# A change to a kernel

A Trainium2 kernel in raw Bass. Each change is traced through the code before it is run; then its result is given, and at the end why.

## The inputs

From the reference program:

~~~python
D_MODEL = 1024
BATCH = 1
SEQ = 512
DEPTH = 1
GRID_W = 64
CTX_LEN = 256
DN_HEADS = 4
DN_DK = 128
DN_DV = 128
DN_QK = DN_HEADS * DN_DK
DN_WIDTH = DN_HEADS * DN_DV
DN_CONV_DIM = 2 * DN_QK + DN_WIDTH
SHORT_CONV = 7
CHUNK = 64
CF_CH = 512
CF_K = 31
D_MIX = DN_WIDTH + CF_CH
OFF_Z = DN_CONV_DIM
OFF_BA = OFF_Z + DN_WIDTH
OFF_CF = OFF_BA + 4 * DN_HEADS
D_IN = OFF_CF + 2 * CF_CH
N_EXPERTS = 64
TOP_K = 6
N_GROUPS = 8
TOPK_GROUPS = 4
D_EXPERT = 256
D_SHARED = 256
ROUTED_SCALE = 2.5
MOE_BLOCK = 128
EPS = 1e-6
DEPTH_2 = 2
HEAD_DIM = 64
D_MIX_2 = D_MODEL
N_GH = 4
GROUP_W = N_GH * HEAD_DIM
IDX_HEADS = 8
IDX_DIM = 64
TOPK_MAX = 256
RET_THETA = 10000.0
GLA_DK = HEAD_DIM // 2
GLA_RANK = 16
GLA_TAU = 16.0
DIFF_DK = HEAD_DIM // 2
ROPE_THETA = 500000.0
ROPE_FRAC = 4
D_FF = 4 * D_MODEL
Q_BLOCK = 128
NEG_INF = -1e30
IN_COLS = sum(IN_SPLITS)
_drawn_inputs = setup_inputs
def setup_inputs(seed=0):
    out = dict(first_inputs(seed))
    for name, value in second_inputs(seed + 1).items():
        if name != "x":
            out[name + "_2"] = value
    return out
def setup_inputs(seed=0):
    import zlib
    import numpy as np
    out = dict(_drawn_inputs(seed))
    spreads = {}
    factors = {'c_ctx': 3.892,
     'dn_norm_g': 2.672,
     'cf_ln_g': 2.974,
     'cf_ln_b': 3.465,
     'attn_pre_g_2': 2.794,
     'attn_post_g_2': 5.723,
     'mlp_pre_g_2': 5.631,
     'mlp_post_g_2': 5.83,
     'gla_ba_2': 5.307,
     'lam_q1_2': 5.341,
     'lam_k1_2': 4.022,
     'lam_q2_2': 8.0,
     'lam_k2_2': 6.051,
     'head_norm_g_2': 5.362}
    for name, (base, spread) in spreads.items():
        noise = np.random.default_rng([zlib.crc32(name.encode()), seed]).standard_normal(out[name].shape)
        drawn = base * np.exp(spread * noise) if base else spread * noise
        out[name] = jnp.asarray(drawn.astype(out[name].dtype))
    for name, factor in factors.items():
        out[name] = (out[name] * factor).astype(out[name].dtype)
    return out
~~~

## The kernel

This version passes the check below. Parts that the changes do not touch are left out, as marked.

~~~python
from contextlib import ExitStack
import math
import numpy as np
import concourse.bass as bass
from concourse import mybir
F32 = mybir.dt.float32
I32 = mybir.dt.int32
U32 = mybir.dt.uint32
ACT = mybir.ActivationFunctionType
ALU = mybir.AluOpType
AX = mybir.AxisListType
P = 128
T = 512
NT = T // P
D = 1024
# ... lines 16 to 30 left out
        self.sem = nc.alloc_semaphore(name)
        ctx.sems.append(self.sem)
        self.n = self.base = 0
    def up(self, by=1):
        self.n += by
        return by
# ... lines 37 to 42 left out
        self.nc, self.banks, self.ident = nc, banks, ident
# ... lines 44 to 56 left out
class Modulation:
    HALF = 256
    def __init__(self, nc, ctx, name, jobs, slots, acc, rows, bank, ones, out):
        self.nc, self.slots, self.acc, self.rows = nc, slots, acc, rows
        self.bank, self.ones, self.out = bank, ones, out
        self.halves = [(w.rearrange("(k p) n -> p k n", p=P)[:, :, c:c + self.HALF], cond)
                       for w, cond in jobs for c in range(0, w.shape[1], self.HALF)]
        self.tiles = len(self.halves) // 2
        self.loaded = [Signal(ctx, nc, f"{name}_loaded{r}") for r in range(len(slots))]
        self.step, self.scaled, self.reduced, self.copied = (
            Signal(ctx, nc, f"{name}_{s}") for s in ("step", "scaled", "reduced", "copied"))
# ... lines 68 to 130 left out
class RowModulation:
    COLS, GROUPS = 512, 4
    def __init__(self, nc, ctx, name, jobs, slots, rows, out):
        self.nc, self.slots, self.rows, self.out = nc, slots, rows, out
# ... lines 135 to 185 left out
AK_ID, AK_TRI, AK_BLK, AK_HALF, AK_ONE, AK_EYE = (n * P for n in (0, 1, 3, 4, 6, 7))
# ... lines 187 to 191 left out
    same = i[:, None] // 64 == i[None] // 64
# ... lines 193 to 205 left out
        blk, half = i >> (l + 1), (i >> l) & 1
# ... lines 207 to 210 left out
def mixers(nc, X, x_in, c, ctx_in, c_ctx, w_mod, b_mod, g_mix, w_in, w_out, conv_w, a_log, dt_bias, norm_g,
           cf_w, cf_b, cf_ln_g, cf_ln_b, c_2, mod_w_2, mod_later, consts):
    pe_, act_, dve_, pool_ = nc.tensor, nc.scalar, nc.vector, nc.gpsimd
    with Scope(nc) as ctx:
        def sb(name, cols, parts=P, dt=F32):
            return ctx.enter_context(nc.sbuf_tensor(f"{name}_a", [parts, cols], dt))
        def sig(name):
            return Signal(ctx, nc, f"{name}_a")
# ... lines 219 to 221 left out
        ring = sb("ring", 2 * 4096)
        K = sb("consts", AK_COLS)
# ... lines 224 to 229 left out
        GB = sb("gateb", D)
        GBB = sb("gate_bias", D)
        VR, VC = SQ, sb("vcols", 2 * P)
        MC = sb("modcols", 32)
        S = sb("small", 512)
        NG, LG, LB = sb("norm_g", P), sb("ln_g", 512), sb("ln_b", 512)
        PS = ctx.enter_context(nc.psum_tensor("ps_a", [P, 8, 512], F32))
# ... lines 237 to 239 left out
        x3 = part(X, 0, NT * D, a=NT)
# ... lines 241 to 252 left out
        ident, ones = part(K, AK_ID, P), part(K, AK_ONE, P)
# ... lines 254 to 262 left out
        own_v, own_a, own_g = sig("dve"), sig("act"), sig("pool")
# ... lines 264 to 268 left out
        def cols(w, a, b):
# ... lines 270 to 276 left out
        before = [max([m for m in range(n) if slot_of[m] == slot_of[n]], default=None) for n in range(len(tiles))]
# ... lines 278 to 680 left out
        scaled = arena(D)
# ... lines 682 to 693 left out
        def rows(c):
# ... lines 695 to 1003 left out
        def out_dve(s, n):
            dve_.wait_ge(o_mm.sem, 2 * (s - NCT) + n + 1)
            for d in range(2):
                c, t = chunk(d, n), TILE_AT[d][s]
                x = o3[rows(c), t - NCT, :]
                if (t, c) in visited:
                    dve_.wait_ge(o_ev.sem, o_ev.n)
                    dve_.tensor_tensor(x, x, PS[rows(c), OB, :], ALU.add).then_inc(o_ev.sem, o_ev.up())
                else:
                    visited.add((t, c))
                    dve_.tensor_copy(x, PS[rows(c), OB, :]).then_inc(o_ev.sem, o_ev.up())
# ... lines 1015 to 1117 left out
        def heads_dve():
# ... lines 1119 to 1128 left out
            for t in range(NT):
                for half in range(2):
# ... lines 1131 to 1136 left out
                    dve_.tensor_tensor(x3[:, t, c_], x3[:, t, c_], tmp, ALU.add).then_inc(w_fin.sem, w_fin.up())
        def heads_out_act(k):
            turn = cturn_h if k >= 4 else dturn_h
            b = turn.bank(act_)
            act_.activation(heT[:, k, :], b, ACT.Copy).then_inc(turn.copied.sem, turn.copied.up())
# ... lines 1142 to 1179 left out
        block = ctx.enter_context(nc.Block())
        @block.sync
        def _(sp):
            loads_sp(sp)
            for n in range(len(tiles)):
# ... lines 1185 to 1193 left out
                if before[n] is not None and n < len(tiles) - 2:
                    sp.wait_ge(w_used.sem, before[n] + 1)
# ... lines 1196 to 1262 left out
NE, GROUPS, KEEP, TOP6 = 64, 8, 4, 6
DE = 256
ROUTED = 2.5
N_BIG, LOOPED, UNROLL, N_EARLY = 16, 2, 2, 3
EMPTY = 65536
N_PAIR = (NE - N_BIG) // 2
N_OVER = 32
N_STATIC = N_PAIR + N_BIG - LOOPED
FIRST_OVER = N_PAIR + N_BIG
NBLK = FIRST_OVER + N_OVER
W_SLOTS, RING_IO = 4, 3
BK_ID, BK_STRICT, BK_ONES, BK_TOK, BK_IOTA = 0, P, 2 * P, 3 * P, 3 * P + NT
# ... lines 1275 to 1279 left out
def moe_constants():
# ... lines 1281 to 1291 left out
    first = np.maximum(N_EARLY - np.arange(NE), 0) * 1024.0
    c[0, BK_EARLY:BK_EARLY + NE] = first
    c[0:NE, BK_FIRST] = first
    for t in range(NT):
        c[:, BK_DEST + t * TOP6:BK_DEST + (t + 1) * TOP6] = (t * P + i[:, None]) * 8 + np.arange(TOP6)[None] - EMPTY
    return c
def moe(nc, X, mod, b_mod, g_ffn, router_w, router_bias, w_gate, w_up, w_down, s_gate, s_up, s_down,
# ... lines 1299 to 1305 stand in the diff
        def sig(name):
            return Signal(ctx, nc, f"{name}_m")
        HT = sb("hT", KD * T)
        SH = sb("shared", NT * D)
        W = sb("w", 3 * 6144)
        GY = sb("rows_io", 2 * RING_IO * D)
        GA, YB = GY[:, 0:RING_IO * D], GY[:, RING_IO * D:2 * RING_IO * D]
        GT = sb("gatheredT", 2 * D)
        SAS = sb("shared_act", 2 * D)
        K = sb("consts", BK_COLS)
        VR, VC, MC = sb("vrows", P), sb("vcols", 64), sb("modcols", 16)
        S = sb("small", 64)
# ... lines 1318 to 1320 left out
        R = [sb(f"route{i}", NT * NE) for i in range(7)]
        R4 = sb("eights", NT * 64)
        SL = sb("slots", NT * 8)
# ... lines 1324 to 1331 stand in the diff
        OR, M2 = sb("order", NE), sb("rank_rows", 3 * NE + N_OVER + 1)
        JK = sb("junk", 2 * NE)
        RS = sb("spread_rows", 3 * NE)
        GB = sb("gateb", D)
        GF = sb("gfinal", D)
        PS = ctx.enter_context(nc.psum_tensor("ps_m", [P, 8, 512], F32))
        x3 = X[:, :].rearrange("p (t d) -> p t d", t=NT)
        sh3 = SH[:, :].rearrange("p (t d) -> p t d", t=NT)
# ... lines 1340 to 1343 left out
        ident, strict, ones = K[:, BK_ID:BK_ID + P], K[:, BK_STRICT:BK_STRICT + P], K[:, BK_ONES:BK_ONES + P]
        ms, rs = S[:, 0:8], S[:, 8:12]
        minus_half = S[:, 40:44]
        own_v, own_a, own_g = sig("dve"), sig("act"), sig("pool")
# ... lines 1348 to 1357 left out
        def vec_pe():
            pe_.wait_ge(ld_const.sem, 16)
            pe_.wait_ge(ld_vec.sem, 16 * 3)
            pe_.transpose(PS[:, 0, 0:40], VR[0:40, :], ident[0:40, 0:40]).then_inc(vec_turned.sem, vec_turned.up())
# ... lines 1362 to 1368 left out
        def gate_dve():
            dve_.wait_ge(ld_row.sem, 16 * 3)
            dve_.tensor_tensor(GB[:, :], GB[:, :], GT[:, 0:D], ALU.add).then_inc(gb_ready.sem, gb_ready.up())
# ... lines 1372 to 1377 left out
        def norm_act():
            for t in range(2):
                act_.activation(HT[:, t * D:(t + 1) * D], x3[:, t, :], ACT.Square, accum_out=ms[:, t:t + 1]).then_inc(sq.sem, sq.up())
            act_.wait_ge(rs_s.sem, 1)
            for t in range(2, NT):
                act_.activation(xn[:, t, :], x3[:, t, :], ACT.Copy, scale=rs[:, t:t + 1]).then_inc(xn_a.sem, xn_a.up())
            act_.wait_ge(mod_cols.sem, 1)
            for k in range(1, KD, 2):
                bank = oturn.bank(act_)
                act_.activation(hT[:, k, :], bank, ACT.Identity, scale=MC[:, 8 + k:9 + k], bias=MC[:, k:k + 1]).then_inc(oturn.copied.sem, oturn.copied.up())
        def rows_act():
            for n in range(2 * NT):
                bank = rturn.bank(act_)
                act_.activation(XN[:, n * 512:(n + 1) * 512], bank, ACT.Copy).then_inc(rturn.copied.sem, rturn.copied.up())
# ... lines 1392 to 1401 left out
        def norm_dve():
            dve_.wait_ge(rs_s.sem, 1)
            for t in range(2):
                dve_.tensor_scalar(xn[:, t, :], x3[:, t, :], rs[:, t:t + 1], None, ALU.mult).then_inc(xn_s.sem, xn_s.up())
# ... lines 1406 to 1420 left out
        ro_mm, ro_e, ro_mask, ro_cnt, ro_pos, ro_rank, ro_order, ro_nob, ro_before, ro_rows, ro_spread, ro_passes, ro_count, ro_hot, ro_tab, ro_table = (
# ... lines 1422 to 1432 left out
        def router_act():
            act_.wait_ge(ro_mm.sem, 1)
            act_.activation(scores, PS[:, 0, 0:NT * NE], ACT.Exp, scale=-1.0).then_inc(ro_e.sem, ro_e.up())
        def router_dve():
# ... lines 1437 to 1453 left out
            for t in range(NT):
# ... lines 1455 to 1465 left out
                V.tensor_reduce(WK[:, t * 8:(t + 1) * 8], u, AX.X, ALU.add).then_inc(own_v.sem, own_v.up())
                V.wait_ge(own_v.sem, own_v.n)
            V.tensor_scalar(WK[:, :], WK[:, :], KEEP - 0.5, NEG, ALU.is_gt, ALU.mult).then_inc(own_v.sem, own_v.up())
# ... lines 1469 to 1483 left out
            V.tensor_scalar(above, above, -1.0, float(TOP6), ALU.mult, ALU.add).then_inc(own_v.sem, own_v.up())
# ... lines 1485 to 1494 left out
        cnt, above_n, ties, rank, big, cap, base, tmp, extra, nob, upto, jump, before = [CB[0:NE, n:n + 1] for n in range(13)]
        order_p = PS[:, 6, 64:64 + NE]
        base_row, cap_row, jump_row = [RS[:, n * NE:(n + 1) * NE].rearrange("p (o e) -> p o e", o=1).to_broadcast([P, NT, NE]) for n in range(3)]
        def ranks_dve():
            V = dve_
            def step():
                V.wait_ge(own_v.sem, own_v.n)
# ... lines 1502 to 1518 left out
            V.tensor_scalar(tmp, rank, 64.0, float(64 * N_BIG + N_PAIR * P), ALU.mult, ALU.add).then_inc(own_v.sem, own_v.up())
# ... lines 1520 to 1525 left out
            V.tensor_scalar(M2[0:NE, 0:NE], ident[0:NE, 0:NE], base, None, ALU.mult).then_inc(own_v.sem, own_v.up())
            V.tensor_scalar(M2[0:NE, NE:2 * NE], ident[0:NE, 0:NE], cap, None, ALU.mult).then_inc(own_v.sem, own_v.up())
            V.wait_ge(ro_before.sem, 1)
            V.tensor_copy(before, PS[0:NE, 6, 0:1]).then_inc(own_v.sem, own_v.up())
            step()
            V.tensor_tensor(upto, before, nob, ALU.add).then_inc(own_v.sem, own_v.up())
            V.scalar_tensor_tensor(jump, before, float(P), tmp, ALU.mult, ALU.subtract).then_inc(own_v.sem, own_v.up())
# ... lines 1533 to 1537 left out
            V.tensor_scalar(M2[0:NE, 2 * NE:3 * NE], ident[0:NE, 0:NE], jump, None, ALU.mult).then_inc(ro_rows.sem, ro_rows.up())
        def slots_dve():
            V = dve_
            def step():
                V.wait_ge(own_v.sem, own_v.n)
# ... lines 1543 to 1546 left out
            V.tensor_copy(S[0:1, 60:61], S[0:1, 40:41]).then_inc(ro_passes.sem, ro_passes.up())
# ... lines 1548 to 1568 left out
            V.tensor_scalar(ADR[:, :], SLI[:, :], 7, None, ALU.logical_shift_right).then_inc(own_v.sem, own_v.up())
# ... lines 1570 to 1575 left out
            for t in range(NT):
                part = R4[:, 32 + t * 8:32 + t * 8 + TOP6].rearrange("p (k o) -> p k o", o=1).to_broadcast([P, TOP6, P])
                lane = iota.rearrange("p (o n) -> p o n", o=1).to_broadcast([P, TOP6, P])
                V.tensor_tensor(hot_part[t], lane, part, ALU.is_equal).then_inc(ro_hot.sem, ro_hot.up())
                for k in range(TOP6):
                    V.tensor_scalar(hot_block[t][k], iota[:, 0:NBLK], R4[:, t * 8 + k:t * 8 + k + 1],
                                    K[:, BK_DEST + t * TOP6 + k:BK_DEST + t * TOP6 + k + 1],
                                    ALU.is_equal, ALU.mult).then_inc(ro_hot.sem, ro_hot.up())
            V.tensor_scalar(CF[0:1, 4:4 + N_OVER], PS[0:1, 7, 3 * NE:3 * NE + N_OVER], float(NE - 1), None, ALU.min).then_inc(own_v.sem, own_v.up())
            V.tensor_scalar(CF[0:1, 0:1], PS[0:1, 7, 3 * NE + N_OVER:3 * NE + N_OVER + 1], float(LOOPED + UNROLL - 1), None, ALU.add).then_inc(own_v.sem, own_v.up())
            step()
            V.tensor_copy(CI[0:1, CI_OVER:CI_OVER + N_OVER], CF[0:1, 4:4 + N_OVER]).then_inc(ro_count.sem, ro_count.up())
            V.tensor_copy(CI[0:1, 0:1], CF[0:1, 0:1]).then_inc(ro_count.sem, ro_count.up())
# ... lines 1589 to 1597 stand in the diff
            V.tensor_tensor(wd, scores, mask, ALU.mult).then_inc(own_v.sem, own_v.up())
            V.wait_ge(own_v.sem, own_v.n)
            V.tensor_reduce(above, v3(wd), AX.X, ALU.add).then_inc(own_v.sem, own_v.up())
# ... lines 1601 to 1607 left out
            for t in range(NT):
                for k in range(TOP6):
                    n = t * TOP6 + k
# ... lines 1611 to 1613 left out
                    V.scalar_tensor_tensor(o, sel[:, t * NE:(t + 1) * NE], SL[:, t * 8 + k:t * 8 + k + 1], wd[:, t * NE:(t + 1) * NE],
                                           ALU.is_equal, ALU.mult, accum_out=WK[:, t * 8 + k:t * 8 + k + 1]).then_inc(own_v.sem, own_v.up())
# ... lines 1616 to 1640 left out
        def table_pe():
            for t in range(NT):
                pe_.wait_ge(ro_hot.sem, (t + 1) * (TOP6 + 1))
# ... lines 1644 to 1646 left out
        sg_mm, sg_silu, sg_a, sd_mm, sd_ev = (sig(n) for n in ("sg_mm", "sg_silu", "sg_a", "sd_mm", "sd_ev"))
# ... lines 1648 to 1657 left out
        def shared_down_pe():
            pe_.wait_ge(sg_a.sem, 2)
            for n in range(2 * NT):
                t, half = n // 2, n % 2
                if n >= 2:
                    pe_.wait_ge(sd_ev.sem, n - 1)
                for c in range(2):
                    mm = pe_.matmul(PS[:, 6 + n % 2, :], sa[:, c, t * P:(t + 1) * P], shd[:, c, half * 512:(half + 1) * 512], start=c == 0, stop=c == 1)
                mm.then_inc(sd_mm.sem, sd_mm.up())
# ... lines 1667 to 1670 left out
        def shared_down_act():
            for n in range(2 * NT):
                act_.wait_ge(sd_mm.sem, n + 1)
                act_.activation(SH[:, n * 512:(n + 1) * 512], PS[:, 6 + n % 2, :], ACT.Copy).then_inc(sd_ev.sem, sd_ev.up())
# ... lines 1675 to 1677 left out
        ga_loaded = [sig(f"ga_loaded{r}") for r in range(RING_IO)]
        ix_set, iy_set = [sig(f"ix_set{r}") for r in range(RING_IO)], [sig(f"iy_set{r}") for r in range(RING_IO)]
        y_stored = [sig(f"y_stored{r}") for r in range(RING_IO)]
# ... lines 1681 to 1686 stand in the diff
            block_of.append(N_PAIR + s)
            experts_of.append([CI_BIG + s])
        rest, bigs = N_STATIC - N_EARLY, N_EARLY
        for s in range(rest):
            if (s + 1) * (rest - N_PAIR) // rest > s * (rest - N_PAIR) // rest:
                block_of.append(N_PAIR + bigs)
                experts_of.append([CI_BIG + bigs])
                bigs += 1
            else:
                pair = N_EARLY + s - bigs
                block_of.append(pair)
                experts_of.append([CI_PAIR + 2 * pair, CI_PAIR + 2 * pair + 1])
        slots_of = []
        for s in range(N_STATIC):
            slots_of.append([(len(loads) + n) % W_SLOTS for n in range(len(experts_of[s]))])
            loads += [(s, column) for column in experts_of[s]]
        n_loads = len(loads)
        static_loads = [sum(1 for j in range(n_loads) if j % W_SLOTS == w) for w in range(W_SLOTS)]
        static_rows = [sum(1 for s in range(N_STATIC) if s % RING_IO == r) for r in range(RING_IO)]
        loop_slot = [n_loads % W_SLOTS, (n_loads - 1) % W_SLOTS]
# ... lines 1707 to 1714 stand in the diff
            eng.wait_ge(ro_count.sem, 2)
            n = eng.value_load(CI[0:1, 0:1], min_val=LOOPED + UNROLL - 1, max_val=LOOPED + UNROLL - 1 + N_OVER)
            return n // UNROLL
        def sp_fetch(sp):
            def fetch_gate_up(e, w):
                for m, src in enumerate((w_gate, w_up)):
                    sp.dma_start(gu_w[w][:, :, m, :], src[bass.ds(e, 1), :, :].rearrange("o (p k) n -> p (o k) n", p=P)).then_inc(w_loaded[w].sem, 16)
            def fetch_down(e, w):
                sp.dma_start(dn_w[w], w_down[bass.ds(e, 1), :, :].rearrange("o (p k) n -> p (o k) n", p=P)).then_inc(dn_loaded[w].sem, 16)
# ... lines 1724 to 1729 left out
        def sp_blocks(sp):
# ... lines 1731 to 1752 left out
            with sp.Fori(0, n) as i:
                for r in range(UNROLL):
                    e = sp.value_load(CI[0:1, bass.ds(i * UNROLL + (CI_OVER - LOOPED + r), 1)], min_val=0, max_val=NE - 1)
                    sp.wait_ge(gu_mm.sem, i * UNROLL + (N_STATIC + r - 1))
                    fetch_gate_up(e, loop_slot[r])
                    sp.wait_ge(dn_done.sem, i * UNROLL + (N_STATIC + r - 1))
                    fetch_down(e, loop_slot[r])
        def pool_blocks():
            def gather(s):
                if s >= RING_IO:
                    pool_.wait_ge(x_mm.sem, s - RING_IO + 1)
# ... lines 1764 to 1775 stand in the diff
                pool_.tensor_copy(IDX[:, g:g + 1], TAB[:, bass.ds(block, 1)]).then_inc(ix_set[g].sem, 1)
                pool_.wait_ge(ix_set[g].sem, times)
                pool_.nop(nofuse=True)
# ... lines 1779 to 1799 stand in the diff
                elif s == N_STATIC - 3:
# ... lines 1801 to 1815 stand in the diff
                pe_.wait_ge(x_ev.sem, 2 * done)
            for half in range(2):
                for k in range(4):
                    mm = pe_.transpose(PS[:, half, k * P:(k + 1) * P], row_k[ring][:, 4 * half + k, :], ident)
            mm.then_inc(x_mm.sem, 1)
        def gate_up_pe(s, slots, landed, done):
            for w, count in zip(slots, landed):
                pe_.wait_ge(w_loaded[w].sem, count * 32)
            pe_.wait_ge(x_ev.sem, 2 * done + 2)
            if s > 0:
                pe_.wait_ge(gu_a.sem, done)
            rows = P // len(slots)
# ... lines 1828 to 1832 left out
        def turn_a_pe(s, done):
            pe_.wait_ge(gu_a.sem, done + 1)
            if s > 0:
                pe_.wait_ge(at_ev.sem, done)
# ... lines 1837 to 1839 left out
        def down_pe(s, slots, landed, done):
            for w, count in zip(slots, landed):
                pe_.wait_ge(dn_loaded[w].sem, count * 16)
            pe_.wait_ge(at_ev.sem, done + 1)
            if s > 0:
                pe_.wait_ge(dn_ev_a.sem, done)
                pe_.wait_ge(dn_ev_v.sem, done)
            rows = P // len(slots)
# ... lines 1848 to 1854 left out
        def pe_blocks():
# ... lines 1856 to 1872 left out
            with pe_.Fori(0, n) as i:
# ... lines 1874 to 1877 left out
                done = i * UNROLL + N_STATIC
                gate_up_pe(N_STATIC, slots_of[N_STATIC], loaded(0, i), done)
                turn(1, i)
                down_pe(N_STATIC + 1, slots_of[N_STATIC + 1], [i + static_loads[loop_slot[1]]], i * UNROLL + (N_STATIC - 1))
                turn_a_pe(N_STATIC, done)
                gate_up_pe(N_STATIC + 1, slots_of[N_STATIC + 1], loaded(1, i), i * UNROLL + (N_STATIC + 1))
                turn(0, i + 1)
                down_pe(N_STATIC, slots_of[N_STATIC], loaded(0, i), done)
                turn_a_pe(N_STATIC + 1, i * UNROLL + (N_STATIC + 1))
            down_pe(N_STATIC + 1, slots_of[N_STATIC + 1], [n + static_loads[loop_slot[1]]], n * UNROLL + (N_STATIC - 1))
            pe_.wait_ge(x_ev.sem, n * (2 * UNROLL) + (2 * N_STATIC + 2))
        def copy_x_act(s, done):
            act_.wait_ge(x_mm.sem, done + 1)
            act_.activation(GT[:, (s % 2) * D:(s % 2) * D + 512], PS[:, 0, :], ACT.Copy).then_inc(x_ev.sem, 1)
# ... lines 1892 to 1905 stand in the diff
                if s + 1 < N_STATIC:
                    copy_x_act(s + 1, s + 1)
                else:
# ... lines 1909 to 1911 left out
                if s >= 1:
                    out(s - 1)
            n = trips(act_)
# ... lines 1915 to 1931 stand in the diff
            dve_.tensor_copy(GT[:, (s % 2) * D + 512:(s % 2) * D + 1024], PS[:, 1, :]).then_inc(x_ev.sem, 1)
        def gated_dve(s, done):
            dve_.wait_ge(gu_silu.sem, done + 1)
# ... lines 1935 to 1951 stand in the diff
                if s + 1 < N_STATIC:
                    copy_x_dve(s + 1, s + 1)
                else:
                    copy_x_dve(N_STATIC, N_STATIC)
                if s >= 1:
                    out(s - 1)
# ... lines 1958 to 2003 stand in the diff
            def scale(t):
# ... lines 2005 to 2041 stand in the diff
        def combine_act():
            for t in range(NT):
                act_.wait_ge(added.sem, t + 1)
                act_.activation(HT[:, t * D:(t + 1) * D], x3[:, t, :], ACT.Square, accum_out=ms[:, t:t + 1]).then_inc(fin_sq.sem, fin_sq.up())
# ... lines 2046 to 2052 left out
        block = ctx.enter_context(nc.Block())
        @block.sync
        def _(sp):
            def cols(w, a, b):
# ... lines 2057 to 2071 left out
            sp.dma_start(h_rows.rearrange("(t p) d -> p t d", p=P), xn).then_inc(rows_stored.sem, rows_stored.up(16))
            sp_blocks(sp)
            combine_sp(sp)
        @block.gpsimd
# ... lines 2076 to 2081 stand in the diff
            final_pool()
        @block.tensor
        def _(pe):
            vec_pe()
# ... lines 2086 to 2093 left out
            shared_pe(0, 1, 4)
            shared_pe(1, 0)
            table_pe()
# ... lines 2097 to 2103 stand in the diff
            router_act()
            rows_act()
            shared_silu_act()
            act_blocks()
            combine_act()
        @block.vector
# ... lines 2110 to 2126 left out
CH = 64
TOPK = min(256, T // 4)
RING = 3
# ... lines 2130 to 2144 left out
K_ID, K_MASK, K_D = 0, P, P + LEVELS * P
# ... lines 2146 to 2154 left out
        blk, half = i >> (l + 1), (i >> l) & 1
# ... lines 2156 to 2160 left out
        same = (q[None] // CH) == (i[:, None] // CH)
# ... lines 2162 to 2165 left out
    for o, half, theta in ((0, 32, 10000.0), (32, 8, 500000.0)):
# ... lines 2167 to 2173 left out
def layers(nc, X, x_out, c_2, positions, mods, next_mod_w, params, consts, first_ring, first_loaded):
    pe_, act_, dve_, pool_ = nc.tensor, nc.scalar, nc.vector, nc.gpsimd
    NL = len(params)
    with Scope(nc) as ctx:
        signals = []
        def sb(name, cols, parts=P, dt=F32):
            return ctx.enter_context(nc.sbuf_tensor(f"{name}_l", [parts, cols], dt))
        def sig(name):
            signals.append(Signal(ctx, nc, f"{name}_l"))
            return signals[-1]
        HT = sb("hT", KD * T)
        AR = sb("arena", PW * NT + 12 * T)
        ring = sb("ring", (RING - 1) * 8 * 512)
        PN = sb("pT_notsel", 4096)
        SM = sb("work", 2048)
        K = sb("consts", K_COLS)
# ... lines 2190 to 2193 left out
        MC = sb("modcols", 32)
        GL = sb("gla", 3 * T)
        S = sb("small", 304)
# ... lines 2197 to 2200 left out
        PS = ctx.enter_context(nc.psum_tensor("ps_l", [P, 8, 512], F32))
        x3 = X[:, :].rearrange("p (t d) -> p t d", t=NT)
# ... lines 2203 to 2213 left out
        ident = K[:, K_ID:K_ID + P]
# ... lines 2215 to 2236 left out
        own_v = own_dve[0]
        def cols(w, a, b):
            return w.rearrange("(k p) n -> p k n", p=P)[:, :, a:b]
        def rows(w, m):
# ... lines 2241 to 2392 left out
        class Normed:
# ... lines 2394 to 2418 left out
            def low_act(self, t):
                act_.wait_ge(mod_cols.sem, mod_cols.at(2))
                act_.wait_ge(self.turned.sem, self.turned.at(2 * t + 1))
                for k in range(4):
                    act_.activation(hT[:, k, t * P:(t + 1) * P], PS[:, 2 * t, k * P:(k + 1) * P], ACT.Identity,
                                    scale=MC[:, self.scale + k:self.scale + k + 1], bias=MC[:, self.shift + k:self.shift + k + 1]).then_inc(self.low.sem, self.low.up())
# ... lines 2425 to 2879 left out
        def gla_start_dve():
            last = b3[:, :, CH - 1:CH]
# ... lines 2882 to 3063 left out
        def next_tiles(l, j):
            done = [sum(next_halves(l, i) for i in range(1, n)) // 2 for n in (j, j + 1)]
            return done[1] - done[0] if j > 1 else done[1]
        def block(l, j):
# ... lines 3068 to 3248 left out
        halves = fT.rearrange("p (a o) t -> p a o t", o=2)
# ... lines 3250 to 3841 left out
def program(nc, a, out, consts_a, consts_b, consts_c):
    with ExitStack() as ctx:
        X = ctx.enter_context(nc.sbuf_tensor("x", [P, NT * D], F32))
# ... lines 3845 to 3873 left out
~~~

## The check

Each version is built for the chip and then run in the instruction-level simulator with its race detector on. The run must end, and the outputs must be finite and agree with the reference within bounds. A version can fail by a data race, a semaphore race, a deadlock, NaN or inf, wrong values, a read of memory that it has not written, or a refusal by the build. The simulator fills memory that was never written with NaN and refuses most reads of bytes that still belong to an earlier tile.

## Change 1, to the kernel above

~~~diff
--- before.py
+++ after.py
@@ -1299,7 +1299,8 @@
         g_final, consts, XN, tile_src, tile_dst, tile_loaded):
     pe_, act_, dve_, pool_ = nc.tensor, nc.scalar, nc.vector, nc.gpsimd
     h_rows = nc.dram_tensor("h_rows", [T, D], F32).ap()
-    y_rows = nc.dram_tensor("y_rows", [T * 8, D], F32).ap()
+    y_sum = nc.dram_tensor("y_sum", [T, D], F32).ap()
+    slot_w = nc.dram_tensor("slot_w", [T * 8, 1], F32).ap()
     with Scope(nc) as ctx:
         def sb(name, cols, parts=P, dt=F32):
             return ctx.enter_context(nc.sbuf_tensor(f"{name}_m", [parts, cols], dt))
@@ -1324,8 +1325,10 @@
         WK = sb("slotw", NT * 8)
         SLI, ADR = sb("sloti", NT * 8, dt=I32), sb("addr", NT * 8, dt=I32)
         TABF = sb("tablef", NBLK)
-        TAB, DST = sb("table", NBLK + UNROLL, dt=I32), sb("dest", NBLK, dt=I32)
+        TAB, DST = sb("table", NBLK + UNROLL, dt=I32), sb("dest", NBLK + UNROLL, dt=I32)
         IDX, IDY = sb("index", RING_IO, dt=I32), sb("indexy", RING_IO, dt=I32)
+        IDT, WS = sb("indext", RING_IO, dt=I32), sb("slot_weight", RING_IO)
+        HALF = sb("halves", 2 * N_PAIR, dt=I32)
         CI = sb("passes", CI_OVER + N_OVER, dt=I32)
         CF = sb("passesf", 4 + N_OVER)
         CB = sb("ranks", 16)
@@ -1589,9 +1592,9 @@
             V.wait_ge(ro_tab.sem, 1)
             V.tensor_scalar(TABF[:, :], PS[:, 0, 0:NBLK], float(EMPTY), None, ALU.add).then_inc(own_v.sem, own_v.up())
             step()
-            V.tensor_copy(DST[:, :], TABF[:, :]).then_inc(own_v.sem, own_v.up())
+            V.tensor_copy(DST[:, 0:NBLK], TABF[:, :]).then_inc(own_v.sem, own_v.up())
             step()
-            V.tensor_scalar(TAB[:, 0:NBLK], DST[:, :], 3, None, ALU.logical_shift_right).then_inc(ro_table.sem, ro_table.up())
+            V.tensor_scalar(TAB[:, 0:NBLK], DST[:, 0:NBLK], 3, None, ALU.logical_shift_right).then_inc(ro_table.sem, ro_table.up())
         def weights_dve():
             V = dve_
             above = S[:, 32:36]
@@ -1681,6 +1684,8 @@
         x_mm, x_ev, gu_mm, gu_silu, gu_a, at_mm, at_ev, dn_mm, dn_done, dn_ev_a, dn_ev_v = (
             sig(n) for n in ("x_mm", "x_ev", "gu_mm", "gu_silu", "gu_a", "at_mm", "at_ev", "dn_mm", "dn_done", "dn_ev_a", "dn_ev_v"))
         padded, y_all = sig("padded"), sig("y_all")
+        it_set, ws_loaded = [sig(f"it_set{r}") for r in range(RING_IO)], [sig(f"ws_loaded{r}") for r in range(RING_IO)]
+        wk_set, wk_stored, sum_set, half_set = sig("wk_set"), sig("wk_stored"), sig("sum_set"), sig("half_set")
         hg = [GT[:, i * D:(i + 1) * D].rearrange("p (k s) -> p k s", k=KD) for i in range(2)]
         block_of, experts_of, loads = [], [], []
         for s in range(N_EARLY):
@@ -1707,8 +1712,11 @@
         loop_ring = [N_STATIC % RING_IO, (N_STATIC - 1) % RING_IO]
         for r in range(UNROLL):
             slots_of.append([loop_slot[r]])
+        static_stored = [sum(16 * len(experts_of[s]) for s in range(N_STATIC) if s % RING_IO == r) for r in range(RING_IO)]
         def weights_at(s, w):
             return sum(1 for j in range(n_loads) if j % W_SLOTS == w and loads[j][0] <= s)
+        def stored_at(s):
+            return sum(16 * len(experts_of[q]) for q in range(s + 1) if q % RING_IO == s % RING_IO)
         def rows_at(s):
             return sum(1 for q in range(s + 1) if q % RING_IO == s % RING_IO)
         def trips(eng):
@@ -1764,12 +1772,37 @@
                 pool_.indirect_dma_start(out=GA[:, s % RING_IO * D:(s % RING_IO + 1) * D], out_offset=None, in_=h_rows,
                                          in_offset=bass.IndirectOffsetOnAxis(ap=TAB[:, block_of[s]:block_of[s] + 1].bitcast(U32), axis=0),
                                          bounds_check=T - 1, oob_is_err=False).then_inc(ga_loaded[s % RING_IO].sem, 16)
+            def add_rows(index, ring):
+                pool_.indirect_dma_start(out=y_sum, out_offset=bass.IndirectOffsetOnAxis(ap=index.bitcast(U32), axis=0),
+                                         in_=YB[:, ring * D:(ring + 1) * D], in_offset=None,
+                                         bounds_check=T - 1, oob_is_err=False, compute_op=ALU.add).then_inc(y_stored[ring].sem, 16)
             def scatter(s):
+                ring = s % RING_IO
                 pool_.wait_ge(dn_ev_a.sem, s + 1)
                 pool_.wait_ge(dn_ev_v.sem, s + 1)
-                pool_.indirect_dma_start(out=y_rows, out_offset=bass.IndirectOffsetOnAxis(ap=DST[:, block_of[s]:block_of[s] + 1].bitcast(U32), axis=0),
-                                         in_=YB[:, s % RING_IO * D:(s % RING_IO + 1) * D], in_offset=None,
-                                         bounds_check=T * 8 - 1, oob_is_err=False).then_inc(y_stored[s % RING_IO].sem, 16)
+                if s == 0:
+                    pool_.wait_ge(sum_set.sem, 16)
+                else:
+                    pool_.wait_ge(y_stored[(s - 1) % RING_IO].sem, stored_at(s - 1))
+                b = block_of[s]
+                if len(experts_of[s]) == 2:
+                    add_rows(HALF[:, b:b + 1], ring)
+                    pool_.wait_ge(y_stored[ring].sem, stored_at(s) - 16)
+                    add_rows(HALF[:, N_PAIR + b:N_PAIR + b + 1], ring)
+                else:
+                    add_rows(TAB[:, b:b + 1], ring)
+            def weigh(s):
+                pool_.indirect_dma_start(out=WS[:, s % RING_IO:s % RING_IO + 1], out_offset=None, in_=slot_w,
+                                         in_offset=bass.IndirectOffsetOnAxis(ap=DST[:, block_of[s]:block_of[s] + 1].bitcast(U32), axis=0),
+                                         bounds_check=T * 8 - 1, oob_is_err=False).then_inc(ws_loaded[s % RING_IO].sem, 16)
+            def weigh_loop(r, block, times):
+                g = loop_ring[r]
+                pool_.tensor_copy(IDY[:, g:g + 1], DST[:, bass.ds(block, 1)]).then_inc(iy_set[g].sem, 1)
+                pool_.wait_ge(iy_set[g].sem, times)
+                pool_.nop(nofuse=True)
+                pool_.indirect_dma_start(out=WS[:, g:g + 1], out_offset=None, in_=slot_w,
+                                         in_offset=bass.IndirectOffsetOnAxis(ap=IDY[:, g:g + 1].bitcast(U32), axis=0),
+                                         bounds_check=T * 8 - 1, oob_is_err=False).then_inc(ws_loaded[g].sem, 16)
             def gather_loop(r, block, done, times):
                 g = loop_ring[r]
                 pool_.wait_ge(x_mm.sem, done)
@@ -1779,21 +1812,25 @@
                 pool_.indirect_dma_start(out=GA[:, g * D:(g + 1) * D], out_offset=None, in_=h_rows,
                                          in_offset=bass.IndirectOffsetOnAxis(ap=IDX[:, g:g + 1].bitcast(U32), axis=0),
                                          bounds_check=T - 1, oob_is_err=False).then_inc(ga_loaded[g].sem, 16)
-            def scatter_loop(r, block, done, times):
+            def scatter_loop(r, block, done, times, ahead):
                 g = loop_ring[r]
                 pool_.wait_ge(dn_ev_a.sem, done)
                 pool_.wait_ge(dn_ev_v.sem, done)
-                pool_.tensor_copy(IDY[:, g:g + 1], DST[:, bass.ds(block, 1)]).then_inc(iy_set[g].sem, 1)
-                pool_.wait_ge(iy_set[g].sem, times)
+                pool_.wait_ge(y_stored[(N_STATIC - 2) % RING_IO].sem, static_stored[(N_STATIC - 2) % RING_IO])
+                pool_.wait_ge(y_stored[loop_ring[1 - r]].sem, ahead)
+                pool_.tensor_copy(IDT[:, g:g + 1], TAB[:, bass.ds(block, 1)]).then_inc(it_set[g].sem, 1)
+                pool_.wait_ge(it_set[g].sem, times)
                 pool_.nop(nofuse=True)
-                pool_.indirect_dma_start(out=y_rows, out_offset=bass.IndirectOffsetOnAxis(ap=IDY[:, g:g + 1].bitcast(U32), axis=0),
-                                         in_=YB[:, g * D:(g + 1) * D], in_offset=None,
-                                         bounds_check=T * 8 - 1, oob_is_err=False).then_inc(y_stored[g].sem, 16)
+                add_rows(IDT[:, g:g + 1], g)
             first = FIRST_OVER - LOOPED
-            pool_.wait_ge(padded.sem, 1)
+            pool_.wait_ge(padded.sem, 5)
             pool_.wait_ge(ro_table.sem, 1)
             for s in range(RING_IO + 1):
                 gather(s)
+            for h in range(2):
+                p = slice(h * 64, (h + 1) * 64)
+                pool_.tensor_copy(HALF[p, h * N_PAIR:(h + 1) * N_PAIR], TAB[p, 0:N_PAIR]).then_inc(half_set.sem, half_set.up())
+                pool_.wait_ge(half_set.sem, half_set.n)
             for s in range(N_STATIC):
                 if s + RING_IO + 1 < N_STATIC:
                     gather(s + RING_IO + 1)
@@ -1801,15 +1838,30 @@
                     gather_loop(0, first, N_STATIC - 2, 1)
                 elif s == N_STATIC - 1:
                     gather_loop(1, first + 1, N_STATIC, 1)
-                if s >= 1:
+                if s == 0:
+                    pool_.wait_ge(wk_set.sem, 1)
+                    pool_.dma_start(slot_w.rearrange("(t p k) o -> p t (k o)", p=P, k=8), WK[:, :].rearrange("p (t k) -> p t k", t=NT)).then_inc(wk_stored.sem, 16)
+                    pool_.wait_ge(sd_ev.sem, 2 * NT)
+                    pool_.dma_start(y_sum.rearrange("(t p) d -> p t d", p=P), sh3).then_inc(sum_set.sem, 16)
+                    pool_.wait_ge(wk_stored.sem, 16)
+                    weigh(0)
+                    weigh(1)
+                else:
                     scatter(s - 1)
+                    if s + 1 < N_STATIC:
+                        weigh(s + 1)
+                    else:
+                        weigh_loop(0, first, 1)
             n = trips(pool_)
+            stored_0, stored_1 = static_stored[loop_ring[0]], static_stored[loop_ring[1]]
             with pool_.Fori(0, n) as i:
                 gather_loop(0, i * UNROLL + (first + UNROLL), i * UNROLL + (N_STATIC + 1), i + 2)
-                scatter_loop(1, i * UNROLL + (first - 1), i * UNROLL + N_STATIC, i + 1)
+                scatter_loop(1, i * UNROLL + (first - 1), i * UNROLL + N_STATIC, i + 1, i * 16 + stored_0)
+                weigh_loop(1, i * UNROLL + (first + 1), i + 1)
                 gather_loop(1, i * UNROLL + (first + UNROLL + 1), i * UNROLL + (N_STATIC + 2), i + 2)
-                scatter_loop(0, i * UNROLL + first, i * UNROLL + (N_STATIC + 1), i + 1)
-            scatter_loop(1, n * UNROLL + (first - 1), n * UNROLL + N_STATIC, n + 1)
+                scatter_loop(0, i * UNROLL + first, i * UNROLL + (N_STATIC + 1), i + 1, i * 16 + stored_1)
+                weigh_loop(0, i * UNROLL + (first + UNROLL), i + 2)
+            scatter_loop(1, n * UNROLL + (first - 1), n * UNROLL + N_STATIC, n + 1, n * 16 + stored_0)
         def turn_pe(s, ring, landed, done):
             pe_.wait_ge(ga_loaded[ring].sem, landed)
             if s > 0:
@@ -1892,14 +1944,15 @@
         def silu_act(done):
             act_.wait_ge(gu_mm.sem, done + 1)
             act_.activation(SA[:, 0:DE], PS[:, 2, 0:DE], ACT.Silu).then_inc(gu_silu.sem, 1)
-        def out_act(ring, done, before):
+        def out_act(ring, done, before, weighed):
             act_.wait_ge(dn_mm.sem, done + 1)
+            act_.wait_ge(ws_loaded[ring].sem, weighed)
             if before is not None:
                 act_.wait_ge(y_stored[ring].sem, before)
-            act_.activation(YB[:, ring * D:ring * D + 512], PS[:, 4, :], ACT.Copy).then_inc(dn_ev_a.sem, 1)
+            act_.activation(YB[:, ring * D:ring * D + 512], PS[:, 4, :], ACT.Copy, scale=WS[:, ring:ring + 1]).then_inc(dn_ev_a.sem, 1)
         def act_blocks():
             def out(s):
-                out_act(s % RING_IO, s, 16 * (rows_at(s) - 1) if s >= RING_IO else None)
+                out_act(s % RING_IO, s, stored_at(s - RING_IO) if s >= RING_IO else None, 16 * rows_at(s))
             copy_x_act(0, 0)
             for s in range(N_STATIC):
                 silu_act(s)
@@ -1915,17 +1968,18 @@
             with act_.Fori(0, n) as i:
                 silu_act(i * UNROLL + N_STATIC)
                 copy_x_act(N_STATIC + 1, i * UNROLL + (N_STATIC + 1))
-                out_act(loop_ring[1], i * UNROLL + (N_STATIC - 1), i * 16 + 16 * (static_rows[loop_ring[1]] - 1))
+                out_act(loop_ring[1], i * UNROLL + (N_STATIC - 1), i * 16 + static_stored[loop_ring[1]] - 16 * len(experts_of[N_STATIC - 1]), i * 16 + 16 * static_rows[loop_ring[1]])
                 silu_act(i * UNROLL + (N_STATIC + 1))
                 copy_x_act(N_STATIC, i * UNROLL + (N_STATIC + 2))
-                out_act(loop_ring[0], i * UNROLL + N_STATIC, i * 16 + 16 * static_rows[loop_ring[0]])
-            out_act(loop_ring[1], n * UNROLL + (N_STATIC - 1), n * 16 + 16 * (static_rows[loop_ring[1]] - 1))
+                out_act(loop_ring[0], i * UNROLL + N_STATIC, i * 16 + static_stored[loop_ring[0]], i * 16 + 16 * (static_rows[loop_ring[0]] + 1))
+            out_act(loop_ring[1], n * UNROLL + (N_STATIC - 1), n * 16 + static_stored[loop_ring[1]] - 16, n * 16 + 16 * static_rows[loop_ring[1]])
             for ring in range(RING_IO):
                 if ring in loop_ring:
-                    act_.wait_ge(y_stored[ring].sem, n * 16 + 16 * static_rows[ring])
+                    act_.wait_ge(y_stored[ring].sem, n * 16 + static_stored[ring])
                     act_.wait_ge(ga_loaded[ring].sem, n * 16 + 16 * (static_rows[ring] + 1))
                 else:
-                    act_.wait_ge(y_stored[ring].sem, 16 * static_rows[ring])
+                    act_.wait_ge(y_stored[ring].sem, static_stored[ring])
+            act_.wait_ge(ws_loaded[loop_ring[0]].sem, n * 16 + 16 * (static_rows[loop_ring[0]] + 1))
             act_.activation(S[:, 61:62], S[:, 0:1], ACT.Copy).then_inc(y_all.sem, y_all.up())
         def copy_x_dve(s, done):
             dve_.wait_ge(x_mm.sem, done + 1)
@@ -1935,17 +1989,18 @@
             if s > 0:
                 dve_.wait_ge(at_mm.sem, done)
             dve_.tensor_tensor(SA[:, DE:2 * DE], SA[:, 0:DE], PS[:, 2, DE:2 * DE], ALU.mult).then_inc(gu_a.sem, 1)
-        def out_dve(ring, done, before):
+        def out_dve(ring, done, before, weighed):
             dve_.wait_ge(dn_done.sem, done + 1)
+            dve_.wait_ge(ws_loaded[ring].sem, weighed)
             if before is not None:
                 dve_.wait_ge(y_stored[ring].sem, before)
-            dve_.tensor_copy(YB[:, ring * D + 512:(ring + 1) * D], PS[:, 5, :]).then_inc(dn_ev_v.sem, 1)
+            dve_.tensor_scalar(YB[:, ring * D + 512:(ring + 1) * D], PS[:, 5, :], WS[:, ring:ring + 1], None, ALU.mult).then_inc(dn_ev_v.sem, 1)
         def copy_a_dve(s, done):
             dve_.wait_ge(at_mm.sem, done + 1)
             dve_.tensor_copy(AT[:, (s % 2) * DE:(s % 2 + 1) * DE], PS[:, 3, 0:DE]).then_inc(at_ev.sem, 1)
         def dve_blocks():
             def out(s):
-                out_dve(s % RING_IO, s, 16 * (rows_at(s) - 1) if s >= RING_IO else None)
+                out_dve(s % RING_IO, s, stored_at(s - RING_IO) if s >= RING_IO else None, 16 * rows_at(s))
             copy_x_dve(0, 0)
             for s in range(N_STATIC):
                 gated_dve(s, s)
@@ -1958,46 +2013,28 @@
                 copy_a_dve(s, s)
                 if s == 0:
                     weights_dve()
-                if s == 1:
-                    diag_dve()
+                    dve_.wait_ge(own_v.sem, own_v.n)
+                    dve_.tensor_copy(S[:, 62:63], WK[:, 0:1]).then_inc(wk_set.sem, wk_set.up())
             n = trips(dve_)
             with dve_.Fori(0, n) as i:
                 gated_dve(N_STATIC, i * UNROLL + N_STATIC)
                 copy_x_dve(N_STATIC + 1, i * UNROLL + (N_STATIC + 1))
-                out_dve(loop_ring[1], i * UNROLL + (N_STATIC - 1), i * 16 + 16 * (static_rows[loop_ring[1]] - 1))
+                out_dve(loop_ring[1], i * UNROLL + (N_STATIC - 1), i * 16 + static_stored[loop_ring[1]] - 16 * len(experts_of[N_STATIC - 1]), i * 16 + 16 * static_rows[loop_ring[1]])
                 copy_a_dve(N_STATIC, i * UNROLL + N_STATIC)
                 gated_dve(N_STATIC + 1, i * UNROLL + (N_STATIC + 1))
                 copy_x_dve(N_STATIC, i * UNROLL + (N_STATIC + 2))
-                out_dve(loop_ring[0], i * UNROLL + N_STATIC, i * 16 + 16 * static_rows[loop_ring[0]])
+                out_dve(loop_ring[0], i * UNROLL + N_STATIC, i * 16 + static_stored[loop_ring[0]], i * 16 + 16 * (static_rows[loop_ring[0]] + 1))
                 copy_a_dve(N_STATIC + 1, i * UNROLL + (N_STATIC + 1))
-            out_dve(loop_ring[1], n * UNROLL + (N_STATIC - 1), n * 16 + 16 * (static_rows[loop_ring[1]] - 1))
-        N_PE = 4
+            out_dve(loop_ring[1], n * UNROLL + (N_STATIC - 1), n * 16 + static_stored[loop_ring[1]] - 16, n * 16 + 16 * static_rows[loop_ring[1]])
         y_loaded = [sig(f"y_loaded{t}") for t in range(NT)]
-        diags, sum_mm = sig("diags"), sig("sum_mm")
-        added, scaled, final_s = sig("added"), sig("scaled"), sig("final_s")
-        yk = [c.rearrange("p (k d) -> p k d", k=TOP6) for c in [W[:, t * 6144:(t + 1) * 6144] for t in range(3)] + [GY[:, :]]]
-        diag = [[SAS[:, (t * N_PE + k) * P:(t * N_PE + k + 1) * P] for k in range(N_PE)] for t in range(NT)]
-        def diag_dve():
-            dve_.wait_ge(sd_mm.sem, 2 * NT)
-            for t in range(NT):
-                for k in range(N_PE):
-                    dve_.tensor_scalar(diag[t][k], ident, WK[:, t * 8 + k:t * 8 + k + 1], None, ALU.mult).then_inc(diags.sem, diags.up())
+        added, final_s = sig("added"), sig("final_s")
+        y_sums = [W[:, t * 6144:t * 6144 + D] for t in range(3)] + [W[:, D:2 * D]]
         def combine_sp(sp):
             sp.wait_ge(y_all.sem, 1)
-            rows = y_rows.rearrange("(t p k) d -> t p k d", p=P, k=8)
             for t in range(NT):
-                sp.dma_start(yk[t], rows[t, :, 0:TOP6, :]).then_inc(y_loaded[t].sem, y_loaded[t].up(16))
+                sp.dma_start(y_sums[t], y_sum[t * P:(t + 1) * P, :]).then_inc(y_loaded[t].sem, y_loaded[t].up(16))
             sp.dma_start(tile_dst, tile_src).then_inc(tile_loaded.sem, tile_loaded.up(16))
-        def combine_pe():
-            pe_.wait_ge(diags.sem, NT * N_PE)
-            for t in range(NT):
-                pe_.wait_ge(y_loaded[t].sem, 16)
-                for half in range(2):
-                    for k in range(N_PE):
-                        mm = pe_.matmul(PS[:, 2 * t + half, :], diag[t][k], yk[t][:, k, half * 512:(half + 1) * 512], start=k == 0, stop=k == N_PE - 1)
-                    mm.then_inc(sum_mm.sem, sum_mm.up())
         def combine_dve():
-            dve_.wait_ge(sd_ev.sem, 2 * NT)
             dve_.wait_ge(ld_row.sem, 16 * 3)
             def step():
                 dve_.wait_ge(own_v.sem, own_v.n)
@@ -2005,37 +2042,10 @@
                 dve_.wait_ge(fin_rs.sem, t + 1)
                 dve_.scalar_tensor_tensor(x3[:, t, :], x3[:, t, :], rs[:, t:t + 1], GF[:, :], ALU.mult, ALU.mult).then_inc(final_s.sem, final_s.up())
             for t in range(NT):
-                dve_.tensor_tensor(sh3[:, t, :], sh3[:, t, :], GB[:, :], ALU.mult).then_inc(own_v.sem, own_v.up())
-            step()
-            for t in range(NT):
-                dve_.tensor_tensor(x3[:, t, :], x3[:, t, :], sh3[:, t, :], ALU.add).then_inc(own_v.sem, own_v.up())
-            step()
-            for t in range(NT):
                 dve_.wait_ge(y_loaded[t].sem, 16)
-                dve_.tensor_scalar(sh3[:, t, :], yk[t][:, N_PE, :], WK[:, t * 8 + N_PE:t * 8 + N_PE + 1], None, ALU.mult).then_inc(own_v.sem, own_v.up())
-                for k in range(N_PE + 1, TOP6):
-                    step()
-                    dve_.scalar_tensor_tensor(sh3[:, t, :], yk[t][:, k, :], WK[:, t * 8 + k:t * 8 + k + 1], sh3[:, t, :],
-                                              ALU.mult, ALU.add).then_inc(own_v.sem, own_v.up())
+                dve_.tensor_tensor(y_sums[t], y_sums[t], GB[:, :], ALU.mult).then_inc(own_v.sem, own_v.up())
                 step()
-                for half in range(2):
-                    cols = slice(half * 512, (half + 1) * 512)
-                    dve_.wait_ge(sum_mm.sem, 2 * t + half + 1)
-                    dve_.tensor_tensor(sh3[:, t, cols], sh3[:, t, cols], PS[:, 2 * t + half, :], ALU.add).then_inc(own_v.sem, own_v.up())
-                    if t == NT - 1:
-                        step()
-                        dve_.tensor_tensor(sh3[:, t, cols], sh3[:, t, cols], GB[:, cols], ALU.mult).then_inc(own_v.sem, own_v.up())
-                        step()
-                        last = dve_.tensor_tensor(x3[:, t, cols], x3[:, t, cols], sh3[:, t, cols], ALU.add)
-                        if half == 0:
-                            last.then_inc(own_v.sem, own_v.up())
-                        else:
-                            last.then_inc(added.sem, added.up())
-                if t < NT - 1:
-                    step()
-                    dve_.tensor_tensor(sh3[:, t, :], sh3[:, t, :], GB[:, :], ALU.mult).then_inc(own_v.sem, own_v.up())
-                    step()
-                    dve_.tensor_tensor(x3[:, t, :], x3[:, t, :], sh3[:, t, :], ALU.add).then_inc(added.sem, added.up())
+                dve_.tensor_tensor(x3[:, t, :], x3[:, t, :], y_sums[t], ALU.add).then_inc(added.sem, added.up())
                 if t >= 1:
                     scale(t - 1)
             scale(NT - 1)
@@ -2076,6 +2086,12 @@
         def _(pool):
             pool.memset(minus_half, -0.5).then_inc(own_g.sem, own_g.up())
             pool.memset(TAB[:, NBLK:NBLK + UNROLL], EMPTY // 8).then_inc(padded.sem, padded.up())
+            pool.memset(DST[:, NBLK:NBLK + UNROLL], EMPTY).then_inc(padded.sem, padded.up())
+            pool.memset(WS[:, :], 0.0).then_inc(padded.sem, padded.up())
+            for h in range(2):
+                pool.wait_ge(padded.sem, padded.n)
+                pool.memset(HALF[h * 64:(h + 1) * 64, (1 - h) * N_PAIR:(2 - h) * N_PAIR], EMPTY // 8).then_inc(padded.sem, padded.up())
+            pool.wait_ge(padded.sem, padded.n)
             norm_pool()
             pool.wait_ge(rows_stored.sem, 16)
             pool_blocks()
@@ -2097,7 +2113,6 @@
             shared_pe(1, 1)
             pe.wait_ge(ro_table.sem, 1)
             pe_blocks()
-            combine_pe()
         @block.scalar
         def _(act):
             norm_act()
~~~

### Trace

1. The hunks in order:
 - DRAM: `y_rows` becomes `y_sum` [512, 1024], and `slot_w` [4096, 1] is added.
 - SBUF: `DST` grows by 2 columns; new `IDT`, `WS` (3 columns each) and `HALF` (48).
 - Router end: `DST[:, 0:NBLK]` is sliced.
 - Signals: `it_set`, `ws_loaded` (3 each), `wk_set`, `wk_stored`, `sum_set`, `half_set`; helpers `static_stored`, `stored_at`.
 - Pool: `add_rows` (accumulating scatter), `weigh`, `weigh_loop`, a serial `scatter`/`scatter_loop`, `HALF` built, two plain stores at s = 0, and new loop arguments.
 - ACT and DVE: `out_*` scale by `WS` and wait for `ws_loaded`, with new `y_stored` counts.
 - DVE: `diag_dve` goes and `wk_set` comes; the combine is shortened. PE: `combine_pe` goes. Pool start: more memsets.

2. Constants. N_PAIR = 24, N_STATIC = 24+16-2 = 38, FIRST_OVER = 40, NBLK = 72, `first` = 38. Early blocks are 24, 25, 26. The rest are 35 steps with 11 big ones; at the last, 35*11//35 = 11 > 34*11//35 = 10, so s = 37 is big, block 37, with one expert. Thus `loop_ring` = [38%3, 37%3] = [2, 1], and `static_stored[1] - 16*len(experts_of[37])` equals the `- 16` in the epilogue.

3. Are `padded` and the fills right? TAB pad 1, DST pad 2, WS 3, then HALF memsets 4 and 5, with waits at 3, 4 and 5. `pool_.wait_ge(padded.sem, 5)` is exact. HALF memsets fill partitions 0-63 of columns 24-47 and partitions 64-127 of columns 0-23. The copies fill the complement. Column b then holds rows 0-63 of pair b and column 24+b rows 64-127; all others hold 8192 > 511 and are skipped. Each copy is followed by a wait on `half_set`, so the Pool cores' lack of mutual ordering does not matter.

4. Can one accumulating DMA name a token twice? The Trainium skill's page on DMA says that only one of the repeated additions lands. A big or overflow block has one expert, whose tokens are distinct. A pair block has two experts, `rows = P // len(slots)` = 64 rows each, and the two `add_rows` take a half each. No repetition within one DMA.

5. Are two accumulates ever in flight together? The same page requires a wait on the earlier semaphore. `scatter(0)` waits `sum_set` 16; `scatter(s)` waits `stored_at(s-1)` on the previous ring; between halves the wait is `stored_at(s) - 16`. Block 37 goes through `scatter_loop(1, first-1, 38, 1, stored_0)`: it waits ring 0 (36%3) at its full static total, so block 36 has landed. Block 38 waits ring 1 >= stored_1, which includes block 37's 16. At i = 1, block 39 waits ring 2 >= 16+stored_0, which is block 38. The epilogue waits n*16+stored_0, the last ring-2 block. The chain is serial throughout.

6. `slot_w`: WK is viewed [p, t, k] and stored at (t*128+p)*8+k, which is the number built in `BK_DEST`. Are WK columns 6 and 7 written? `V.tensor_reduce(WK[:, t * 8:(t + 1) * 8], ...)` writes all eight. The weights end in `own_v` increments in the printed part; DVE waits `own_v.n`, then `wk_set` rises. The Pool waits `wk_set`, stores, waits `wk_stored` 16, and only then gathers. DST was complete before `ro_table`.

7. `y_sum` start: `pool_.wait_ge(sd_ev.sem, 2 * NT)` covers all eight ACT writes of SH, and the new combine no longer writes SH. All 512 rows are written before the first accumulate. Read and write sides have the same [128, 4, 1024] shape.

8. Can step s = 0 on the Pool hang? It first does `gather(4)`, needing x_mm 2, the turn of block 1. Then it needs `wk_set`, raised at DVE s = 0 before DVE reaches `out(0)`. It also needs `sd_ev` 8. The call of `shared_down_act` is in lines left out. ACT's lines 1909 to 1911 hold the rest of the `else` and stand before `if s >= 1: out(s - 1)`; the later lines of the loop are printed and hold no such call. The ACT block list places `shared_silu_act` and `act_blocks` back to back, so the call is ahead of `out(0)` if it is in those lines. The PE call is also unseen, but PE first needs an `out` result at `down_pe` of block 1, since it waits dn_ev_a >= 1 there. On the printed lines no cycle appears.

9. WS reuse. `weigh(s+1)` follows `scatter(s-1)`, which waited dn_ev_a and dn_ev_v >= s, so out(s-2), the last reader of that column, is over. Out(3) waits 16*rows_at(3) = 32 on ring 0, from weigh(3) at s = 2. No later weigh of that ring can increment before out(3), so the count is unambiguous. Skipped rows keep the memset zero or an older finite weight.

10. Loop counts. Ring 1 has 13 static rows, ring 2 has 12. Weigh(37) is issued at s = 36; `weigh_loop(0, 38, 1)` at s = 37 makes ring 2 13*16. Out of block 37: 16*13 on ring 1. Out of block 38: 16*(12+1). In trip i = 0, weigh_loop(1, 39, 1) makes ring 1 14*16, wanted by out(39) at i = 1. `weigh_loop(0, 40, 2)` makes ring 2 14*16, wanted by out(40). A middle trip i = 8 gives ring 1 21*16 before and 22*16 after, matching i*16+16*13. The final ACT wait n*16+16*13 on ring 2 covers the unused last weigh.

11. `y_stored` before reuse: block 37 waits ring 1 at static_stored-16, the total through block 34; block 39 waits the static total. Block 38 waits static_stored[2]. The end waits n*16+static_stored for rings 1 and 2 and the static sum for ring 0. In total ring 1 gets n+1 looped calls, one of which is static block 37. Exact.

12. Index columns: n is at most (3+32)//2 = 17, so i = 16 gives DST column 32+40 = 72 < 74, a padded one. IDT[g] is rewritten only after the opposite scatter has waited for g's completion. IDY[g] is rewritten after out of that ring, which had waited `ws_loaded`. `it_set` times i+1 and n+1, and `iy_set[2]` times 1 then i+2, all agree.

13. Do the engines keep moving in the loop? The Pool orders gather 40, scatter 37, weigh 39, gather 41, scatter 38, weigh 40. ACT and DVE do out 37 then out 38; weigh 38 precedes the loop. PE has no wait on weights of blocks further ahead. No cycle.

14. Combine: ACT has waited all `y_stored` before `y_all`; SP then loads four [128, 1024] slices at W columns 0, 6144, 12288 and 1024. They are disjoint and lie inside the area that the old `yk` loads used after the same signal. PE's last weight reads from those columns precede the dn_mm that ACT waited for. DVE waits `y_loaded[t]`, multiplies by GB, steps and adds to `x3`. The result is x + gate*(shared + weighted sum), as before. `sum_mm`, `diags` and their waits go together; no remaining printed wait names them.

15. Operand rules: DVE `tensor_scalar` has one PSUM tensor and an SBUF pointer scalar; ACT Copy takes an SBUF scale as in `norm_act`. Accumulation is issued from the Pool queue, where the skill's DMA page puts it. No Pool instruction touches PSUM. SBUF growth is 224 bytes plus any padding. `S[:, 62:63]` is a fresh scratch column in the printed lines; a left-out use cannot be excluded.

16. Weighing: the riskiest new access is the accumulating scatter into `y_sum`, closed by `pool_.wait_ge(y_stored[(s - 1) % RING_IO].sem, stored_at(s - 1))`, by the wait between halves, and by `ahead` in the loop. The residual doubt is the unseen place of the shared down projection and unseen users of column 62. The forecast is that the version passes.

Verdict before the run: it passes the check (chance of passing: 82 in 100).

### Result

The version failed with a data race.

~~~text
RaceCondition: Serialization hazard (Pool instruction with Q7 core 4 reading SBUF partitions 64-79 then Pool instruction with Q7 core 0 reading SBUF partitions 64-79): the earlier instruction completes at semaphore $156 >= 32 and engine Pool has only waited for $156 >= 16 when the current instruction issues; two Q7 cores both reading, or both writing, the same 16 SBUF partitions at the same time can corrupt data and hang the Pool engine (seen on trn2 hardware). Make the Pool engine wait for the earlier instruction's completion before it issues the current one.
Earlier instruction:
I-7671 :  PL DMACopy out=[dt.float32@rows_io_m_set:[[6144, 128], [1, 1024]]] in=[dt.float32@h_rows_set:[[1024, 512], [1, 1024]], dt.uint32@table_m_set:[[74, 128], [1, 1]], R[Pool_val_511_7669]] queue=qPoolDynamic mode=Copy oob_is_err=False cce_op=AluOpType.bypass single_packet=False ant_dge_precooked=False  update:S[ga_loaded0_m]+=16
Current instruction:
I-7674 :  PL TensorCopy wait:S[half_set_m]>=1 out=[dt.int32@halves_m_set+3096:[[48, 64], [1, 24]]] in=[dt.int32@table_m_set+4736:[[74, 64], [1, 24]]]  update:S[half_set_m]++1
~~~

## Trying a fix

The earlier instruction raises `ga_loaded0_m`; its count of 32 is ring 0's second gather, `gather(3)`. The Pool knows only 16, that of `gather(0)`: `gather(3)` waits `x_mm` 1, which follows PE's wait on the first load. The current instruction is the `HALF` copy for h = 1. Its operand starts at partition 64, so core 0 reads `TAB` partitions 64-79, where the gather's index read uses core 4. Its `half_set` wait covers only the h = 0 copy. The change placed both copies behind four unfinished gathers; `gather(1)` and `gather(2)` pose the same hazard. A repair that keeps the split copy on the Pool must separate it from all of them. Copying before the first gather does so with existing waits. The start memsets already wait on `padded`; the other printed Pool copies span 128 partitions.

~~~diff
--- before.py
+++ after.py
@@ -1826,10 +1826,10 @@
             pool_.wait_ge(padded.sem, 5)
             pool_.wait_ge(ro_table.sem, 1)
-            for s in range(RING_IO + 1):
-                gather(s)
             for h in range(2):
                 p = slice(h * 64, (h + 1) * 64)
                 pool_.tensor_copy(HALF[p, h * N_PAIR:(h + 1) * N_PAIR], TAB[p, 0:N_PAIR]).then_inc(half_set.sem, half_set.up())
                 pool_.wait_ge(half_set.sem, half_set.n)
+            for s in range(RING_IO + 1):
+                gather(s)
             for s in range(N_STATIC):
                 if s + RING_IO + 1 < N_STATIC:
~~~

Both copies now follow the `padded` and `ro_table` waits and end with a wait for `half_set` 2 before any gather reads `TAB`, so core 0 and core 4 cannot meet on partitions 64-79. No count, tile or signal changes, and the copies need nothing that a gather supplies, so no cycle is added. What remains is a fault that the early stop hid: the accumulating scatters, the unseen place of the shared down projection, or a left-out use of column 62. Chance of passing: 77 in 100.

The patched version passed the check.

The run confirms that the patch cures the overlap in the simulator; it was not run on a chip. It gives up running the copies behind the gathers and keeps the rest of the change. "behind four unfinished gathers" is wrong: the Pool had waited for `gather(0)`, so only `gather(1)`, `gather(2)` and `gather(3)` could be open. "The start memsets already wait on `padded`" is too wide: only the two `HALF` memsets wait on it, and the four before them span 128 partitions.

## Why change 1 failed

The deciding rule comes from the message: two Q7 cores must not both read, or both write, the same 16 partitions at once, and cores are counted from the operand's start. Before the change the printed Pool copies, such as that into `IDX`, covered 128 partitions from 0, so each core met only its own. The hazard is real on trn2, so a chip could return corrupt data or hang.

The trace in hindsight. Step 3 went wrong. It closed with "Each copy is followed by a wait on `half_set`, so the Pool cores' lack of mutual ordering does not matter." That set one copy against the other and never against the gathers just above them, nor asked where each operand starts.

The printed code showed it: `gather(s)` ends in `.then_inc(ga_loaded[s % RING_IO].sem, 16)`, no Pool wait for the last gather stood between it and the copies, and the slice `p` of the second copy starts at 64.

Step 15 checked the Pool only for PSUM and for accumulation, and missed the partition start again. Step 16 named the scatter chain as the riskiest access; the patched version keeps that chain and passes. The counts in steps 2, 10, 11 and 12 hold on a recount.

To carry over. When a Pool compute instruction is added or moved, map its cores from the start partition of each operand. Where it and another Pool instruction, an indirect DMA's index read included, both read or both write the same 16 partitions with different cores, check that the Pool has waited for the earlier one to complete before it issues the later one.
